# A change to a kernel

A Trainium2 kernel in raw Bass. Each change is traced through the code before it is run; then its result is given, and at the end why.

## The inputs

From the reference program:

~~~python
D_MODEL = 1024
BATCH = 1
SEQ = 256
DEPTH = 2
DEC_BATCH = 8
DEC_SEQ = 4
PAST_LEN = 2048
PAGE_SIZE = 128
MIX_WIDTH = D_MODEL
CONV_WIDTH = MIX_WIDTH // 2
CONV_K = 3
DN_HEADS = 4
DN_HEAD_DIM = (MIX_WIDTH - CONV_WIDTH) // DN_HEADS
DN_WIDTH = DN_HEADS * DN_HEAD_DIM
DN_CONV_K = 4
DN_CHUNK = 64
D_FF = 2816
N_EXPERTS = 8
TOP_K = 2
D_EXPERT = D_FF // 2
N_DENSE = (DEPTH + 1) // 2
N_MOE = DEPTH // 2
DEEPNORM_ALPHA = (2.0 * DEPTH) ** 0.25
DEEPNORM_BETA = (8.0 * DEPTH) ** -0.25
LN_EPS = 1e-5
RMS_EPS = 1e-6
OFF_CB = 0
OFF_CC = OFF_CB + CONV_WIDTH
OFF_CH = OFF_CC + CONV_WIDTH
OFF_QKV = OFF_CH + CONV_WIDTH
OFF_Z = OFF_QKV + 3 * DN_WIDTH
OFF_BETA = OFF_Z + DN_WIDTH
OFF_A = OFF_BETA + DN_HEADS
P_TOTAL = OFF_A + DN_HEADS
kernel_name = 'hymba_conv_gdn_deepnorm_adaln_step'
F32 = jnp.float32
_drawn_inputs = setup_inputs
def setup_inputs(seed: int = 0) -> dict:
    key = jax.random.key(seed)
    ks = jax.random.split(key, 32)
    nrm = jax.random.normal
    d = D_MODEL
    dt = jnp.exp(jax.random.uniform(ks[10], (DEPTH, DN_HEADS), F32, np.log(1e-3), np.log(1e-1)))
    return {
        'x_prompt': nrm(ks[0], (BATCH, SEQ, d), F32),
        'x_sample': nrm(ks[1], (DEC_BATCH, DEC_SEQ, d), F32),
        'state_conv': nrm(ks[2], (DEPTH, DEC_BATCH, CONV_K - 1, CONV_WIDTH), F32),
        'state_dn_conv': nrm(ks[3], (DEPTH, DEC_BATCH, DN_CONV_K - 1, 3 * DN_WIDTH), F32),
        'state_dn': 0.1 * nrm(ks[4], (DEPTH, DEC_BATCH, DN_HEADS, DN_HEAD_DIM, DN_HEAD_DIM), F32),
        'c_prompt': nrm(ks[5], (BATCH, d), F32),
        'c_sample': nrm(ks[6], (DEC_BATCH, d), F32),
        'w_in': nrm(ks[7], (DEPTH, d, P_TOTAL), F32) * d ** -0.5,
        'conv_w': nrm(ks[8], (DEPTH, CONV_K, CONV_WIDTH), F32) * CONV_K ** -0.5,
        'dn_conv_w': nrm(ks[9], (DEPTH, DN_CONV_K, 3 * DN_WIDTH), F32) * DN_CONV_K ** -0.5,
        'a_log': jnp.log(jax.random.uniform(ks[11], (DEPTH, DN_HEADS), F32, 1.0, 16.0)),
        'dt_bias': dt + jnp.log(-jnp.expm1(-dt)),
        'dn_norm_w': 1.0 + 0.02 * nrm(ks[12], (DEPTH, DN_HEAD_DIM), F32),
        'w_out': nrm(ks[13], (DEPTH, MIX_WIDTH, d), F32) * MIX_WIDTH ** -0.5 * DEEPNORM_BETA,
        'w_ada': nrm(ks[14], (DEPTH, d, 6 * d), F32) * d ** -0.5 * 0.2,
        'b_ada': 0.02 * nrm(ks[15], (DEPTH, 6 * d), F32),
        'ln_g': 1.0 + 0.02 * nrm(ks[16], (DEPTH, 2, d), F32),
        'ln_b': 0.02 * nrm(ks[17], (DEPTH, 2, d), F32),
        'w_ff_gate': nrm(ks[18], (N_DENSE, d, D_FF), F32) * d ** -0.5,
        'w_ff_up': nrm(ks[19], (N_DENSE, d, D_FF), F32) * d ** -0.5,
        'w_ff_down': nrm(ks[20], (N_DENSE, D_FF, d), F32) * D_FF ** -0.5 * DEEPNORM_BETA,
        'w_router': nrm(ks[21], (N_MOE, d, N_EXPERTS), F32) * d ** -0.5,
        'b_router': 0.01 * nrm(ks[22], (N_MOE, N_EXPERTS), F32),
        'w_exp_gate': nrm(ks[23], (N_MOE, N_EXPERTS, d, D_EXPERT), F32) * d ** -0.5,
        'w_exp_up': nrm(ks[24], (N_MOE, N_EXPERTS, d, D_EXPERT), F32) * d ** -0.5,
        'w_exp_down': nrm(ks[25], (N_MOE, N_EXPERTS, D_EXPERT, d), F32) * D_EXPERT ** -0.5 * DEEPNORM_BETA,
    }
def setup_inputs(seed=0):
    import zlib
    import numpy as np
    out = dict(_drawn_inputs(seed))
    spreads = {}
    factors = {'dn_norm_w': 7.359, 'b_router': 4.078}
    for name, (base, spread) in spreads.items():
        noise = np.random.default_rng([zlib.crc32(name.encode()), seed]).standard_normal(out[name].shape)
        drawn = base * np.exp(spread * noise) if base else spread * noise
        out[name] = jnp.asarray(drawn.astype(out[name].dtype))
    for name, factor in factors.items():
        out[name] = (out[name] * factor).astype(out[name].dtype)
    return out
~~~

## The kernel

This version passes the check below. Parts that the changes do not touch are left out, as marked.

~~~python
from contextlib import ExitStack
import concourse.bass as bass
from concourse import mybir
F32 = mybir.dt.float32
F32R = mybir.dt.float32r
ALU = mybir.AluOpType
ACT = mybir.ActivationFunctionType
AX_X = mybir.AxisListType.X
P = 128
D = 1024
KT = D // P
NP_ = 256
NSEQ = 8
NT = 4
NS = NSEQ * NT
N = NP_ + NS
DEPTH = 2
CW = 512
CT = CW // P
H = 4
QT = 3 * H
CK, DK = 3, 4
CE = NP_ + CK - 1 + NSEQ * (NT + CK - 1)
DE = NP_ + DK - 1 + NSEQ * (NT + DK - 1)
# ... lines 25 to 36 left out
NU = 9
DEC = 8
C1U = [1, 3, 5, 7, 8]
BLK = 2048
RAW = 6
SPLIT = 2
W_IN = [('k', 8), ('k', 9), ('q', 6), ('q', 7), ('v', 10), ('v', 11),
# ... lines 44 to 52 left out
XRAW = 8
XSPLIT = 4
# ... lines 55 to 59 left out
SLOTS = []
# ... lines 61 to 123 left out
def steps_of():
# ... lines 125 to 129 left out
    def more_ada(n=1):
        for _ in range(n):
            if ada:
                a = ada.pop(0)
                if last:
                    s.append(('adaT', *last.pop()))
                s.append(('ada', *a))
                last.append(a)
# ... lines 138 to 142 left out
    for l in range(DEPTH):
# ... lines 144 to 146 left out
        fill = [(m, t) for m in range(6, 14) for t in range(2)]
        def filler(n=1):
            for _ in range(n):
                tile(l, *fill.pop(0))
# ... lines 151 to 157 left out
        def one(*names):
            for name in names:
                s.append((name, l))
# ... lines 161 to 232 left out
        if l == 0:
            more_ada()
        filler()
        one('tokv')
        if l == 0:
            more_ada()
            filler(2)
        filler()
        one('wt')
        filler()
# ... lines 243 to 248 stand in the diff
        filler()
# ... lines 250 to 269 stand in the diff
        flush()
        if l == 1:
            more_ada()
        s += [('nu', l, 0), ('u', l, 1)]
        flush()
        if l == 0:
            s += [('ffn', l), ('lnm', l, 1)]
            more_ada()
# ... lines 278 to 286 left out
STEPS = steps_of()
# ... lines 288 to 293 left out
    one = lambda *b: {x: 1 for x in b}
# ... lines 295 to 343 left out
def positions():
    n = m = a = 0
    out = []
    for s in STEPS:
        out.append((n, m, a))
# ... lines 349 to 355 stand in the diff
UP_CB = FF // 256
UP_ROUNDS = UP_CB // 3
DOWN_K = [8, 8, 6]
FFN_BLOCKS = 2 * UP_CB + 12
# ... lines 360 to 381 stand in the diff
        _f[_b] += _k
def slot_freed(slot):
    kind, v = LOADS[max(x for x in range(len(LOADS)) if x % RAW == slot)]
    if kind == 'lo':
        return lo_of(v)
    return ("bank_full1", v) if kind == 'tile' else ("ada_used", v + 1)
M_END = FFN_BLOCKS
# ... lines 389 to 393 left out
def program(nc, ins, outs, steps=None):
    steps = STEPS if steps is None else steps
    with ExitStack() as ctx:
# ... lines 397 to 399 left out
        def S(name):
            if name not in sems:
                sems[name] = ctx.enter_context(nc.semaphore(name))
            return sems[name]
        bank = [ctx.enter_context(nc.psum_tensor(f"bank{i}", [P, 512], F32)) for i in range(8)]
        full = [S(f"bank_full{i}") for i in range(8)]
        read = [S(f"bank_read{i}") for i in range(8)]
        raw = sb("raw", [P, RAW, BLK])
        raw_at = nc.sbuf_base - 4 * RAW * BLK
        hi = [sb(f"hi{i}", [P, BLK], F32R) for i in range(SPLIT)]
        hi_at = nc.sbuf_base - 4 * SPLIT * BLK
        lo = [sb(f"lo{i}", [P, BLK], F32R) for i in range(SPLIT)]
# ... lines 412 to 414 left out
        uh_at = nc.sbuf_base - 4 * KT * N
        um_at = nc.sbuf_base
        UL = sb("UL", [P, KT, N], F32R)
        UM = nc.alloc_sbuf_tensor_at("UM", [P, KT, N], F32, offset=um_at)
# ... lines 419 to 439 left out
        small = sb("small", [P, 256])
        adas = sb("adas", [P, 512])
# ... lines 442 to 448 stand in the diff
        def at(name, off, shape, dt=F32):
            n = 1
            for x in shape[1:]:
                n *= x
            assert base + 4 * (off + n) <= limit, (name, base + 4 * (off + n) - limit)
            return nc.alloc_sbuf_tensor_at(name, shape, dt, offset=base + 4 * off)
        U = P * NU
        o = 0
        EXT_O = o; o += 4096
        QKV_O = o; o += QT * N
        CH_O = o; o += CT * CE
        Z_O = o; o += H * N
        T_O = o; o += U
# ... lines 462 to 465 left out
        R_O = o; o += 5 * P
# ... lines 467 to 470 left out
        CB_O = o; o += (4 * DE + 7) // 8 * 8
# ... lines 472 to 476 left out
        M = nc.alloc_sbuf_tensor_at("M", [P, NU, P], F32, offset=uh_at)
        MT = nc.alloc_sbuf_tensor_at("MT", [P, NU, P], F32, offset=uh_at + 4 * U)
        V = at("V", QKV_O + 2 * U, [P, NU, P])
        OT = at("OT", QKV_O, [P, H, N])
        RBO = at("RBO", QKV_O + U, [P, H, N])
        CH = at("CH", CH_O, [P, CT, CE])
        Z = at("Z", Z_O, [P, H, N])
        Tm = at("Tm", T_O, [P, NU, P])
        GS = nc.alloc_sbuf_tensor_at("GS", [P, NU, P], F32, offset=lo_at)
        TTm = at("TTm", TT_O, [P, NU, P])
# ... lines 487 to 493 stand in the diff
        SQQ = nc.alloc_sbuf_tensor_at("SQQ", [P, H, N], F32, offset=hi_at + 4 * BLK)
# ... lines 495 to 499 left out
        R = at("R", R_O, [P, 5, P])
# ... lines 501 to 504 left out
        CB = at("CB", CB_O, [P, 4, DE])
        WM = nc.alloc_sbuf_tensor_at("WM", [P, H, NSEQ, 36], F32, offset=lo_at)
        QM = nc.alloc_sbuf_tensor_at("QM", [P, H, NSEQ, 36], F32, offset=lo_at + 4 * BLK)
        X = nc.alloc_sbuf_tensor_at("X", [P, NU, P], F32, offset=hi_at)
# ... lines 509 to 515 stand in the diff
        PIN = at("PIN", 3 * D, [P, 3, P])
        CIN = at("CIN", 3 * D + 3 * P, [1 + NSEQ, D])
# ... lines 518 to 563 left out
        UG = at_m("UG", o, [P, KT, NSLOT])
# ... lines 565 to 574 left out
        HRX = nc.alloc_sbuf_tensor_at("HRX", [P, XT, WMAX], F32, offset=uh_at)
# ... lines 576 to 611 left out
        def x_lo(dve, g):
# ... lines 613 to 615 left out
            dve.tensor_tensor(lo_x[g % XRAW][:, 0:XG[g][2] * XG[g][3]], x_raw(g),
                              hi_x[g % XSPLIT][:, 0:XG[g][2] * XG[g][3]].bitcast(F32),
                              ALU.subtract).then_inc(S("x_lo_made"), 1)
# ... lines 619 to 624 left out
        def w_src(s):
            l, m = s[1], s[2]
            if s[0] == 'pt':
                c = W_IN[m][1] * 256
                return ins['w_in'][l, :, c:c + 256].rearrange("(k p) n -> p k n", p=P)
            return ins['w_out'][l, :, m * 256:m * 256 + 256].rearrange("(k p) n -> p k n", p=P)
        @block.sync
        def _(sp):
# ... lines 633 to 638 left out
            def load(dst_cols, src, kind):
                n = len(owner)
                if n >= RAW:
                    name, v = freed_by(owner[n - RAW])
                    sp.wait_ge(S(name), v)
                sp.dma_start(dst_cols, src).then_inc(S(f"raw_full{n % RAW}"), 16)
                owner.append(kind)
            def step(s, i, base):
# ... lines 647 to 672 left out
                elif k == 'ada':
                    l, c = s[1], s[2]
                    for half in range(2):
                        src = ins['w_ada'][l, half * 512:half * 512 + 512, c * 512:c * 512 + 512]
                        slot = (n + half) % RAW
# ... lines 678 to 684 stand in the diff
                    sp.dma_start(BR[:, :], ins['b_router']).then_inc(S("router_loaded"), 16)
                elif k == 'ffn':
                    wg, wu, wd = ins['w_ff_gate'][0], ins['w_ff_up'][0], ins['w_ff_down'][0]
                    def up_src(w, j):
                        return w[:, bass.ds(j * 256, 256)].rearrange("(k p) n -> p k n", p=P)
                    def dst(n, kk):
                        return raw[:, n % RAW, 0:kk * 256].rearrange("p (k n) -> p k n", k=kk)
                    for b in range(6):
                        load(dst(n + b, KT), up_src((wg, wu)[b % 2], b // 2), ('lo', m + b))
# ... lines 694 to 747 left out
        def _(pool):
            count = [0]
            def then(ins_):
                count[0] += 1
                ins_.then_inc(S("pool_step"), 1)
                pool.wait_ge(S("pool_step"), count[0])
# ... lines 754 to 808 left out
        def _(pe):
            def fill(base, b, nth=1):
                if base[b] + nth - 1 > 0:
                    pe.wait_ge(read[b], base[b] + nth - 1)
            def mm3(out, wh, wl, xh, xl, start, stop):
                pe.matmul(out, wh, xh, start=start, stop=False)
# ... lines 815 to 821 stand in the diff
                    mm = mm3(bank[b][:, 0:N], wh[:, k, t * P:t * P + P], wl[:, k, t * P:t * P + P],
                             xh[:, k, :], xl[:, k, :], start and k == 0, stop and k == kt - 1)
                return mm
            def x_tiles(b, t, g, xh, xl, start=True, stop=True):
                _, _, kk, w_ = XG[g]
                wh = hi_x[g % XSPLIT][:, 0:kk * w_].rearrange("p (k n) -> p k n", k=kk)
                wl = lo_x[g % XRAW][:, 0:kk * w_].rearrange("p (k n) -> p k n", k=kk)
                for k in range(kk):
                    mm = mm3(bank[b][:, 0:N], wh[:, k, t * P:t * P + P], wl[:, k, t * P:t * P + P],
                             xh[:, k, :], xl[:, k, :], start and k == 0, stop and k == kk - 1)
                return mm
            def slot_tiles(out, g, xh, xl, start, stop):
                _, _, kk, w_ = XG[g]
                wh = hi_x[g % XSPLIT][:, 0:kk * w_].rearrange("p (k n) -> p k n", k=kk)
                wl = lo_x[g % XRAW][:, 0:kk * w_].rearrange("p (k n) -> p k n", k=kk)
# ... lines 837 to 841 left out
            def rest_block(g):
# ... lines 843 to 850 left out
                if b < SUP:
                    ci, up, half = b // 4, b // 2 % 2, b % 2
                    x_, to = UG[:, 4 * half:4 * half + 4, SLOTS[i][1]:SLOTS[i][1] + n_], 2 * up + 1
# ... lines 854 to 861 left out
                else:
                    h, q = DOWN[b - SUP]
                    x_, to = HRX[:, 4 * q:4 * q + kk, P:P + n_], (5 if h else 7)
# ... lines 865 to 880 left out
            def mean_part(d):
                return pe.matmul(bank[6][:, 0:N], ones[:, :], xT[:, d, :], start=(d == 0), stop=(d == KT - 1))
            def sum_rows(src, b):
                return pe.matmul(bank[b][:, 0:N], ones[:, :], src, start=True, stop=True)
            def step(s, i, base):
# ... lines 886 to 910 left out
                elif k == 'ada':
# ... lines 912 to 914 left out
                    for half in range(2):
                        slot = (n + half) % RAW
                        pe.wait_ge(S(f"raw_full{slot}"), 16 * ((n + half) // RAW + 1))
# ... lines 918 to 927 left out
                elif k == 'ba':
# ... lines 929 to 931 left out
                    slot = W_SLOT['pt', l, 0]
                    w_ = raw[:, slot, :].rearrange("p (k n) -> p k n", k=KT)
                    for q in range(QTR):
# ... lines 935 to 940 left out
                        if q == 0:
                            pe.wait_ge(S(f"raw_full{slot}"), 16 * (W_TURN['pt', l, 0] + 1))
# ... lines 943 to 947 left out
                elif k == 'st_in':
# ... lines 949 to 952 left out
                    for j in range(CT):
# ... lines 954 to 956 left out
                elif k == 'ba2':
                    fill(base, 7)
# ... lines 959 to 994 stand in the diff
                    for h, b in enumerate((2, 3, 6, 7)):
# ... lines 996 to 1028 left out
                elif k == 'att' or k == 'kk':
# ... lines 1030 to 1033 left out
                    for q, b in enumerate((6, 7, 2) if k == 'att' else (3, 6, 7)):
                        fill(base, b)
                        for x, u in enumerate([4 * q + y for y in range(4)] if q < 2 else [8]):
# ... lines 1037 to 1039 left out
                            else:
                                cols = slice((u % 2) * P, (u % 2) * P + P)
# ... lines 1042 to 1177 left out
                elif k == 'ffn':
                    for b in range(6):
                        fill(base, b)
                    def up_block(r, b, first):
                        name, v = lo_of(m + b)
                        pe.wait_ge(S(name), r * 6 + v)
                        pair = b % 2
                        c = b // 2
# ... lines 1186 to 1192 stand in the diff
                                pe.wait_ge(S("u_split"), QTR * l + q + 1)
                                for t in range(2):
                                    for k in (2 * q, 2 * q + 1):
                                        mm = mm3(bank[t][:, 0:N], wh[:, k, t * P:t * P + P], wl[:, k, t * P:t * P + P],
                                                 UH[:, k, :], UL[:, k, :], k == 0, k == KT - 1)
                        else:
                            for t in range(2):
                                mm = tiles(None, 2 * pair + t, t, m + b, KT, UH, UL)
# ... lines 1201 to 1477 left out
        def _(act):
# ... lines 1479 to 1482 left out
                stores[name] = stores.get(name, 0) + 16
                act.dma_start(dst, src).then_inc(S(name), 16)
# ... lines 1485 to 1491 stand in the diff
                if g >= XSPLIT:
                    act.wait_ge(S("x_mm"), g - XSPLIT + 1)
                act.activation(hi_x[q][:, 0:XG[g][2] * XG[g][3]], x_raw(g), ACT.Copy).then_inc(S("x_hi_made"), 1)
# ... lines 1495 to 1512 left out
            def step(s, i, base):
# ... lines 1514 to 1531 left out
                elif k == 'u' and s[2] == 1:
                    for q in range(QTR):
                        act.wait_ge(S("u_made"), QTR * (2 * l + 1) + q + 1)
                        act.activation(UH[:, 2 * q:2 * q + 2, :], U32[:, 2 * q:2 * q + 2, :], ACT.Copy).then_inc(S("uh_made"), 1)
                elif k == 'xs':
                    act.wait_ge(S("u_made"), QTR * (2 * l + 1))
                    if l == 0:
                        act.activation(xT[:, :, :], xT[:, :, :], ACT.Copy, scale=ALPHA).then_inc(S("x_scaled"), 1)
                    else:
                        scale_x(XAM)
                elif k == 'ba':
# ... lines 1543 to 1554 stand in the diff
                            mm = act.copy(EXT[:, j, DS0:].rearrange("p (s t) -> p s t", s=NSEQ)[:, :, DK - 1:],
                                          bank[b][:, NP_:N].rearrange("p (s t) -> p s t", s=NSEQ))
                            mm.then_inc(read[b], 1)
                        elif what == 'z':
                            got(base, b)
                            act.activation(Z[:, (blk_ - 12) * 2 + t, :], bank[b][:, 0:N], ACT.Silu).then_inc(read[b], 1)
                        elif what == 'c':
                            got(base, b)
                            act.wait_ge(read[t], base[t])
                            act.copy(CTM[:, t, :], bank[b][:, 0:N]).then_inc(read[b], 1)
# ... lines 1565 to 1625 left out
                elif k == 'wt':
                    got(base, 2)
                    act.activation(WT[:, :, :], bank[2][:, :], ACT.Copy, scale=-1.0).then_inc(read[2], 1)
# ... lines 1629 to 1631 left out
                elif k == 'c0':
                    got(base, 7)
                    act.copy(OT[:, :, 0:P], bank[7][:, :].rearrange("p (h t) -> p h t", h=H)).then_inc(read[7], 1)
                elif k == 'c2':
                    got(base, 7)
                    act.copy(OT[:, :, P:NP_], bank[7][:, :].rearrange("p (h t) -> p h t", h=H)).then_inc(read[7], 1)
                    act.wait_ge(read[7], base[7] + 1)
                    act.wait_ge(S("o_dec"), l + 1)
                    act.activation(SQO[:, :, :], OT[:, :, :], ACT.Square).then_inc(S("o_squared"), 1)
# ... lines 1641 to 1648 left out
                elif k == 'cs_out':
                    got(base, 6)
                    act.copy(NSC[:, :], bank[6][0:18, :]).then_inc(read[6], 1)
# ... lines 1652 to 1654 left out
                elif k == 'lnm':
                    if s[2] == 0:
                        for b in (0, 1):
                            act.wait_ge(full[b], base[b])
                        if l == 0:
                            act.wait_ge(S("nst_stored"), 32)
# ... lines 1661 to 1667 left out
                elif k == 'lnv':
                    rsqrt(LNR, (7,), base, 1.0 / D, 0, "ln_rstd")
                    if s == ('lnv', 0, 0):
                        hi_part(m + 1)
                elif k == 'ffn':
                    def after(r, b):
# ... lines 1674 to 1680 stand in the diff
                                act.wait_ge(S("ffn_up_read"), c)
                            for t in range(2):
                                mm = act.activation(SG[:, t, :], bank[t][:, 0:N], ACT.Silu)
                            mm.then_inc(S("ffn_gate_read"), 1)
                        else:
                            act.wait_ge(S("hf_made"), c + 1)
                            act.activation(HH[:, bass.ds(c * 2, 2), :], HF[:, :, :], ACT.Copy).then_inc(S("hh_made"), 1)
# ... lines 1688 to 1698 left out
                elif k == 'moe':
# ... lines 1700 to 1713 left out
                    act.wait_ge(S("nst_stored"), 32 * DEPTH)
# ... lines 1715 to 1720 left out
                    for g in range(XFIRST[DENSE]):
# ... lines 1722 to 1733 left out
                        elif b < XUP:
                            act.wait_ge(S("xhf_made"), r * XCB + (j + 1))
                            act.activation(XHH[:, 2 * j:2 * j + n_t, :], XHF[:, 0:n_t, :], ACT.Copy).then_inc(S("xhh_made"), 1)
# ... lines 1737 to 1744 left out
                        if r == DENSE - 1 and b == XUP + 1:
                            w_ = SLOTS[TILES[DENSE][0]][2]
                            v = slice(SLOTS[TILES[DENSE][0]][1], SLOTS[TILES[DENSE][0]][1] + w_)
                            act.activation(UGH[:, :, 0:w_], UG[:, :, v], ACT.Copy).then_inc(S("ugh_made"), 1)
                    for g in range(XFIRST[DENSE], NX):
# ... lines 1750 to 1793 left out
                        if b == 13 and r + 1 < NE:
# ... lines 1795 to 1797 left out
                            act.activation(UGH[:, :, 0:w_], UG[:, :, v], ACT.Copy).then_inc(S("ugh_made"), 1)
                        if r == NE - 1 and b in (16, 17):
# ... lines 1800 to 1802 left out
                            act.activation(YSH[0:n_, 0, 512 * h:512 * h + 512], (SGX, HFX)[h][0:n_, 1, :],
                                           ACT.Copy).then_inc(S("ysh_made"), 1)
# ... lines 1805 to 1827 left out
        def _(dve):
            count = [0]
            count_u = [0]
            def then(ins_):
                count[0] += 1
                ins_.then_inc(S("dve_step"), 1)
                dve.wait_ge(S("dve_step"), count[0])
# ... lines 1835 to 1847 left out
            def make_u(U, fac, add, q):
# ... lines 1849 to 1853 left out
                for d_ in (2 * q, 2 * q + 1):
                    dve.tensor_scalar(U[:, d_, 0:NP_], xT[:, d_, 0:NP_], fac[:, d_, 0:1], add[:, d_, 0:1],
                                      ALU.mult, ALU.add)
                dve.wait_ge(S("u_scaled"), count_u[0])
                dve.tensor_tensor(v, v, rep(add[:, d, 1:], 3, NT), ALU.add).then_inc(S("u_made"), 1)
            def u_low(l, q):
# ... lines 1860 to 1871 stand in the diff
                k = s[0]
                l = s[1] if len(s) > 1 else 0
# ... lines 1874 to 1878 left out
                elif k == 'params':
# ... lines 1880 to 1890 left out
                    dve.nop().then_inc(S("par_made"), 1)
# ... lines 1892 to 1907 left out
                elif k == 'st_cp':
# ... lines 1909 to 1913 left out
                    dve.tensor_copy(CH[:, :, CS0:].rearrange("p j (s t) -> p j s t", s=NSEQ)[:, :, :, 0:CK - 1],
                                    bank[6][:, 24 * QT:24 * QT + 64].rearrange("p (j s t) -> p j s t", j=CT, s=NSEQ)).then_inc(read[6], 1)
                elif k == 'ba2':
# ... lines 1917 to 1927 left out
                    dve.nop().then_inc(S("ab_made"), 1)
# ... lines 1929 to 1937 left out
                elif k in ('pt', 'wo'):
                    t = s[3]
                    b = t
                    if k == 'wo':
# ... lines 1942 to 1947 left out
                        if s[2] == 3 and t == 1:
                            dve.wait_ge(read[b], base[b] + 1)
                            dve.nop().then_inc(S("x_added"), 1)
                    else:
                        what, blk_ = W_IN[s[2]]
                        if what == 'h':
# ... lines 1954 to 1962 left out
                            if j == CT - 1:
                                dve.wait_ge(read[b], base[b] + 1)
                                dve.tensor_copy(CSC[:, :, 0:2], CH[:, :, CS0 - 2:CS0])
                                then(dve.tensor_copy(CSC[:, :, 2:18].rearrange("p j (s t) -> p j s t", s=NSEQ),
                                                     CH[:, :, CS0:].rearrange("p j (s t) -> p j s t", s=NSEQ)[:, :, :, NT:]))
                                dve.nop().then_inc(S("cs_taken"), 1)
                        elif what == 'b':
                            j = blk_ * 2 + t
                            wk = lambda q: pT[:, 1, 96 + (l * CK + q) * CT + j:97 + (l * CK + q) * CT + j]
                            W_ = CE - CK + 1
                            y = YTM[:, 0:W_]
                            if j > 0:
                                dve.wait_ge(read[1 - t], base[1 - t])
# ... lines 1976 to 1981 stand in the diff
                            dve.tensor_tensor(CH[:, j, NP_:N].rearrange("p (s t) -> p s t", s=NSEQ),
                                              bank[b][:, NP_:N].rearrange("p (s t) -> p s t", s=NSEQ), ys,
# ... lines 1984 to 2012 left out
                elif k == 'gs':
# ... lines 2014 to 2017 left out
                    dve.nop().then_inc(read[2], 1)
                    dve.nop().then_inc(S("gc_made"), 1)
# ... lines 2020 to 2030 left out
                    for b in (3, 6, 7):
                        dve.nop().then_inc(read[b], 1)
# ... lines 2033 to 2066 left out
                elif k == 'kk':
# ... lines 2068 to 2078 left out
                    dve.nop().then_inc(S("m_made"), 1)
                elif k == 'tm':
# ... lines 2081 to 2084 left out
                    dve.tensor_tensor(TTm[:, :, :], rep(ident[:, :], 1, NU), TTm[:, :, :], ALU.subtract).then_inc(S("t_made"), 1)
# ... lines 2086 to 2093 left out
                elif k == 'Y':
                    b, bt, us = GRP[s[3]]
                    n_ = len(us)
                    for t_, bb in ((Tm, b), (TTm, bt)):
# ... lines 2098 to 2101 left out
                        dve.tensor_tensor(v, v, bank[bb][:, 0:n_ * P].rearrange("p (u t) -> p u t", t=P),
                                          ALU.subtract).then_inc(read[bb], 1)
# ... lines 2104 to 2113 left out
                elif k == 'c1':
# ... lines 2115 to 2118 left out
                    dve.tensor_tensor(V[:, DEC, :], bank[3][:, 0:P], WQ[:, 0, :], ALU.subtract).then_inc(read[3], 1)
# ... lines 2120 to 2122 left out
                elif k == 'c2':
                    got(base, 3)
                    dve.tensor_copy(OT[:, :, NP_:N], bank[3][:, 0:P].rearrange("p (h t) -> p h t", h=H)).then_inc(S("o_dec"), 1)
                    dve.nop().then_inc(read[3], 1)
# ... lines 2127 to 2129 left out
                        op = dve.scalar_tensor_tensor(SP[:, h, :], SP[:, h, :], EG[:, h, P - 1:P],
                                                      bank[2][:, h * P:h * P + P], ALU.mult, ALU.add)
# ... lines 2132 to 2150 stand in the diff
                    for b in (0, 1):
# ... lines 2152 to 2159 stand in the diff
                    dve.wait_ge(read[6], base[6] + 1)
                    for q in range(QTR):
                        v = xT[:, 2 * q:2 * q + 2, :]
                        dve.tensor_tensor(v, v, rep(LNM[:, :], 1, 2), ALU.subtract).then_inc(S("x_centred"), 1)
                    dve.wait_ge(S("x_centred"), QTR * (2 * l + s[2] + 1))
                elif k == 'lnv':
                    if s[2] == 0:
                        if l == 0:
                            low(SPLITS[m][0], m, 0, 0)
# ... lines 2169 to 2203 left out
                elif k == 'ffn':
                    dve.wait_ge(S("sd_stored"), 16)
                    dve.wait_ge(S("sp_stored"), 16)
                    def finish(r, c):
# ... lines 2208 to 2217 left out
                        dve.nop().then_inc(S("hf_made"), 1)
                        low(n, m, r, 2 * c + 3)
                        dve.wait_ge(S("hh_made"), j + 1)
                        dve.tensor_tensor(HL[:, bass.ds(j * 2, 2), :], HF[:, :, :], HH[:, bass.ds(j * 2, 2), :].bitcast(F32),
                                          ALU.subtract).then_inc(S("h_split"), 1)
                    for c in range(2):
                        dve.nop().then_inc(S(f"down_read{c}"), 1)
# ... lines 2225 to 2240 left out
                    dve.nop().then_inc(S("x_added"), 1)
                elif k == 'moe':
# ... lines 2243 to 2255 left out
                    dve.tensor_tensor(PR[:, :, :], lg, rep(top, 2, NE), ALU.subtract).then_inc(S("logits_shifted"), 1)
# ... lines 2257 to 2260 left out
                    dve.nop().then_inc(S("sel_made"), 1)
                    def ut_lo(x):
                        dve.wait_ge(S("uth_made"), x + 1)
                        v = slice(x // NTT * 512, x // NTT * 512 + 512)
                        dve.tensor_tensor(UTL[:, x % NTT, v], bank[x][0:TT, :], UTH[:, x % NTT, v].bitcast(F32),
                                          ALU.subtract).then_inc(S("utl_made"), 1)
# ... lines 2267 to 2320 left out
                    for g in range(XFIRST[DENSE]):
# ... lines 2322 to 2326 left out
                        if b < XUP and b % 2 == 1:
# ... lines 2328 to 2335 left out
                            dve.nop().then_inc(S("xhf_made"), 1)
                            dve.wait_ge(S("xhh_made"), r * XCB + (j + 1))
                            dve.tensor_tensor(XHL[:, 2 * j:2 * j + n_t, :], XHF[:, 0:n_t, :],
                                              XHH[:, 2 * j:2 * j + n_t, :].bitcast(F32), ALU.subtract).then_inc(S("xh_split"), 1)
# ... lines 2340 to 2350 left out
                        if r == DENSE - 1 and b == XUP + 2:
# ... lines 2352 to 2354 left out
                            dve.tensor_tensor(UGL[:, :, 0:w_], UG[:, :, v],
                                              UGH[:, :, 0:w_].bitcast(F32), ALU.subtract).then_inc(S("ugl_made"), 1)
# ... lines 2357 to 2369 left out
                    for g in range(XFIRST[DENSE], NX):
# ... lines 2371 to 2400 left out
                        if b == 14 and r + 1 < NE:
# ... lines 2402 to 2404 left out
                            dve.tensor_tensor(UGL[:, :, 0:w_], UG[:, :, v], UGH[:, :, 0:w_].bitcast(F32),
                                              ALU.subtract).then_inc(S("ugl_made"), 1)
                        if r == NE - 1 and b in (16, 17):
# ... lines 2408 to 2416 left out
                            dve.tensor_tensor(YSL[0:n_, 0, v], yf, YSH[0:n_, 0, v].bitcast(F32),
                                              ALU.subtract).then_inc(S("ysl_made"), 1)
                        elif b in (16, 17):
                            h = b - 16
                            dve.wait_ge(S("ysh_made"), 2 * rs + h + 1)
                            for t, i in enumerate(TILES[r]):
                                n_, c = SLOTS[i][2] * SPREAD[i], 512 // SPREAD[i]
                                v = slice(c * h, c * h + c)
                                dve.scalar_tensor_tensor(YSL[0:n_, t, v], bank[(4 if h else 6) + t][0:n_, 0:c],
                                                         GSL[0:n_, i:i + 1], YSH[0:n_, t, v].bitcast(F32),
                                                         ALU.mult, ALU.subtract).then_inc(S("ysl_made"), 1)
# ... lines 2428 to 2463 left out
~~~

## The check

Each version is built for the chip and then run in the instruction-level simulator with its race detector on. The run must end, and the outputs must be finite and agree with the reference within bounds. A version can fail by a data race, a semaphore race, a deadlock, NaN or inf, wrong values, a read of memory that it has not written, or a refusal by the build. The simulator fills memory that was never written with NaN and refuses most reads of bytes that still belong to an earlier tile.

## Change 1, to the kernel above

~~~diff
--- before.py
+++ after.py
@@ -243,6 +243,7 @@
         one('c0')
         filler()
         one('c1')
+        s.append(('wl', l, 0))
         if l == 0:
             more_ada()
             filler()
@@ -250,20 +251,22 @@
         one('c2')
         if l == 0:
             filler()
-        filler(len(fill) - 1)
+        filler(len(fill) - 2)
+        s.append(('wl', l, 1))
+        filler()
         one('cs_out', 'on')
         filler()
         one('og')
-        s.append(('su', l, 0))
-        for m in range(4):
-            for t in range(2):
-                s.append(('wo', l, m, t))
-            if m == 0:
-                s.append(('su', l, 1))
-            if l == 0 and m in (1, 2):
-                more_ada()
-            if m == 2:
-                one('sd_out')
+        s += [('su', l, 0), ('sm', l, 0)]
+        s += [('wo', l, 0, 0), ('wo', l, 0, 1), ('wl', l, 2)]
+        s += [('wo', l, 1, 0), ('sa', l, 0), ('wo', l, 1, 1), ('wl', l, 3)]
+        if l == 0:
+            more_ada()
+        s += [('su', l, 1), ('sm', l, 1), ('wo', l, 2, 0), ('sa', l, 1), ('wo', l, 2, 1)]
+        if l == 0:
+            more_ada()
+        one('sd_out')
+        s += [('wo', l, 3, 0), ('wo', l, 3, 1)]
         s.append(('lnm', l, 0))
         more_ada()
         s.append(('lnv', l, 0))
@@ -349,7 +352,7 @@
         if s[0] == 'ada':
             n, a = n + 2, a + 2
         elif s[0] in ('pt', 'wo') and s[3] == 0:
-            n = n + 1
+            n, m = n + 1, m + (s[0] == 'wo')
         elif s[0] == 'ffn':
             n, m = n + FFN_BLOCKS, m + FFN_BLOCKS
     return out
@@ -360,22 +363,28 @@
 POS = positions()
 W_SLOT = {_s[:3]: _p[0] % RAW for _s, _p in zip(STEPS, POS) if _s[0] in ('pt', 'wo') and _s[3] == 0}
 W_TURN = {_s[:3]: _p[0] // RAW for _s, _p in zip(STEPS, POS) if _s[0] in ('pt', 'wo') and _s[3] == 0}
+W_SPLIT = {_s[:3]: _p[1] for _s, _p in zip(STEPS, POS) if _s[0] == 'wo' and _s[3] == 0}
 SPLITS = []
 for _s, (_n, _m, _a) in zip(STEPS, POS):
+    if _s[0] == 'wo' and _s[3] == 0:
+        SPLITS.append((_n, BLK))
     if _s[0] == 'ffn':
         SPLITS += [(_n + _b, BLK) for _b in range(2 * UP_CB)]
         SPLITS += [(_n + 2 * UP_CB + _b, DOWN_K[_b % 3] * 256) for _b in range(12)]
 F0 = next(p[1] for t, p in zip(STEPS, POS) if t[0] == 'ffn')
-BY_DVE = [F0 <= x < F0 + FFN_BLOCKS for x in range(len(SPLITS))]
 def lo_of(m):
-    return ("lo_made_dve" if BY_DVE[m] else "lo_made"), BY_DVE[:m + 1].count(BY_DVE[m])
+    return "lo_made", m + 1
+def half_of(m):
+    return (m + 1) % SPLIT
 LOADS = []
 _f = [0] * 8
 for _s, (_n, _m, _a) in zip(STEPS, POS):
     if _s[0] == 'ada':
         LOADS += [('ada', _a), ('ada', _a + 1)]
-    elif _s[0] in ('pt', 'wo') and _s[3] == 0:
+    elif _s[0] == 'pt' and _s[3] == 0:
         LOADS.append(('tile', _f[1] + 1))
+    elif _s[0] == 'wo' and _s[3] == 0:
+        LOADS.append(('lo', _m))
     elif _s[0] == 'ffn':
         LOADS += [('lo', _m + _b) for _b in range(FFN_BLOCKS)]
     for _b, _k in banks_of(_s).items():
@@ -442,7 +451,7 @@
         pb = sb("pb", [P, N + P])
         KV8 = sb("KV8", [P, 2, P])
         CSC = sb("CSC", [P, CT, 2 * (1 + NSEQ)])
-        splits = sum(FFN_BLOCKS for x in steps if x[0] == 'ffn')
+        splits = F0 + FFN_BLOCKS
         base = nc.sbuf_base
         base = (base + 63) // 64 * 64
         limit = nc.sbuf_usable_end
@@ -487,7 +496,7 @@
         GI = nc.alloc_sbuf_tensor_at("GI", [P, NU, P], F32, offset=lo_at + 4 * BLK)
         U32 = at("U32", T_O, [P, KT, N])
         NST = nc.alloc_sbuf_tensor_at("NST", [3 * 9, QT * P], F32, offset=hi_at + 4 * BLK)
-        NSC = at("NSC", T_O, [2 * 9, CT * P])
+        NSC = at("NSC", QKV_O + 2 * U, [2 * 9, CT * P])
         ATT = at("ATT", ATT_O, [P, NU, P])
         RB = at("RB", ATT_O, [P, H, N])
         SIN = nc.alloc_sbuf_tensor_at("SIN", [3 * NSEQ, QT * P + CW], F32, offset=hi_at + 4 * BLK)
@@ -509,7 +518,9 @@
         SQO = at("SQO", CB_O, [P, H, N])
         EG = at("EG", EG_O, [P, 5, P])
         CTM = nc.alloc_sbuf_tensor_at("CTM", [P, 2, N], F32, offset=hi_at + 4 * U)
-        YTM = nc.alloc_sbuf_tensor_at("YTM", [P, CE], F32, offset=hi_at + 4 * (U + 2 * N))
+        YTM = at("YTM", R_O, [P, CE])
+        WIH = nc.alloc_sbuf_tensor_at("WIH", [P, KT, N], F32R, offset=uh_at)
+        WIL = at("WIL", T_O, [P, KT, N], F32R)
         XAM = at("XAM", CT_O, [P, 2, KT])
         CST = at("CST", WT_O, [P, QT, 27])
         XIN = at("XIN", 0, [P, 3, D])
@@ -678,7 +689,8 @@
                         load(raw[:, slot, :].rearrange("p (k n) -> p k n", k=4),
                              src.rearrange("(k p) n -> p k n", p=P), ('ada', a + half))
                 elif k in ('pt', 'wo') and s[3] == 0:
-                    load(raw[:, n % RAW, :].rearrange("p (k n) -> p k n", k=KT), w_src(s), ('tile', base[1] + 1))
+                    load(raw[:, n % RAW, :].rearrange("p (k n) -> p k n", k=KT), w_src(s),
+                         ('tile', base[1] + 1) if k == 'pt' else ('lo', m))
                 elif s == ('lnm', 1, 0):
                     sp.wait_ge(S("o_squared"), l + 1)
                     sp.dma_start(WR[:, :, :], ins['w_router'][0].rearrange("(k p) n -> p k n", p=P)).then_inc(S("router_loaded"), 16)
@@ -815,7 +827,7 @@
                 pe.matmul(out, wl, xh, start=False, stop=False)
                 return pe.matmul(out, wh, xl, start=False, stop=stop)
             def tiles(base, b, t, m, kt, xh, xl, start=True, stop=True, nth=1, last=True):
-                s_ = m % SPLIT
+                s_ = half_of(m)
                 wh = hi[s_][:, 0:kt * 256].rearrange("p (k n) -> p k n", k=kt)
                 wl = lo[s_][:, 0:kt * 256].rearrange("p (k n) -> p k n", k=kt)
                 for k in range(kt):
@@ -959,36 +971,42 @@
                     for c in range(3):
                         mm = pe.matmul(bank[7][:, 8 * c:8 * c + 8], pb[:, c * P:c * P + P], sel[:, 0:8], start=True, stop=True)
                     mm.then_inc(full[7], 1)
-                elif k in ('pt', 'wo'):
+                elif k == 'pt':
                     t = s[3]
                     slot = W_SLOT[s[:3]]
                     if t == 0:
                         pe.wait_ge(S(f"raw_full{slot}"), 16 * (W_TURN[s[:3]] + 1))
+                    fill(base, t)
+                    w_ = raw[:, slot, :].rearrange("p (k n) -> p k n", k=KT)
+                    for d in range(KT):
+                        mm = pe.matmul(bank[t][:, 0:N], w_[:, d, t * P:t * P + P], UM[:, d, :], start=(d == 0), stop=(d == KT - 1))
+                    mm.then_inc(full[t], 1)
+                elif k == 'wo':
+                    t = s[3]
+                    x = W_SPLIT[s[:3]]
+                    if t == 0:
+                        pe.wait_ge(S("lo_made"), x + 1)
                         if s[2] == 0:
-                            fill(base, 0)
                             fill(base, 1)
                     fill(base, t)
-                    w_ = raw[:, slot, :].rearrange("p (k n) -> p k n", k=KT)
-                    def part(t, ds):
-                        for d in ds:
-                            if k == 'pt':
-                                x_ = UM[:, d, :]
-                            else:
-                                x_ = CH[:, d, 0:N] if d < CT else OT[:, d - CT, :]
-                            mm = pe.matmul(bank[t][:, 0:N], w_[:, d, t * P:t * P + P], x_, start=(d == 0), stop=(d == KT - 1))
-                        return mm
-                    if k == 'wo' and s[2] == 0:
+                    if s[2] > 0:
+                        tiles(None, t, t, x, KT, WIH, WIL).then_inc(full[t], 1)
+                    elif t == 0:
+                        wh = hi[half_of(x)][:, :].rearrange("p (k n) -> p k n", k=KT)
+                        wl = lo[half_of(x)][:, :].rearrange("p (k n) -> p k n", k=KT)
+                        for ds in [range(CT - 1)] + [(d,) for d in range(CT - 1, KT)]:
+                            pe.wait_ge(S("w_split"), KT * l + ds[-1] + 1)
+                            for y in range(2):
+                                for d in ds:
+                                    mm = mm3(bank[y][:, 0:N], wh[:, d, y * P:y * P + P], wl[:, d, y * P:y * P + P],
+                                             WIH[:, d, :], WIL[:, d, :], d == 0, d == KT - 1)
+                                if d == KT - 1:
+                                    mm.then_inc(full[y], 1)
+                    if s[2] == 3:
                         if t == 0:
-                            part(0, range(CT))
-                            part(1, range(CT))
-                            pe.wait_ge(S("o_gated"), l + 1)
-                        part(t, range(CT, KT)).then_inc(full[t], 1)
-                    else:
-                        part(t, range(KT)).then_inc(full[t], 1)
-                    if k == 'wo' and s[2] > 0:
-                        if s[2] == 1 and t == 0:
                             fill(base, 6)
-                        mean_part(2 * s[2] + t - 2)
+                        for d in (range(4), range(4, 6))[t]:
+                            mean_part(d)
                 elif k == 'ss':
                     pe.wait_ge(S("squared"), 2 * H * l + H * (1 if s[2] == 'k' else 2))
                     sq = SQ if s[2] == 'k' else SQQ
@@ -1186,7 +1204,7 @@
                         if not (first and c == 0):
                             pe.wait_ge(S("ffn_gate_read") if pair == 0 else S("ffn_up_read"), r * 3 + c)
                         if r == 0 and b == 0 and first:
-                            s_ = m % SPLIT
+                            s_ = half_of(m)
                             wh = hi[s_][:, :].rearrange("p (k n) -> p k n", k=KT)
                             wl = lo[s_][:, :].rearrange("p (k n) -> p k n", k=KT)
                             for q in range(QTR):
@@ -1485,7 +1503,7 @@
             def hi_part(m):
                 n, cols = SPLITS[m]
                 act.wait_ge(S(f"raw_full{n % RAW}"), 16 * (n // RAW + 1))
-                act.activation(hi[m % SPLIT][:, 0:cols], raw[:, n % RAW, 0:cols], ACT.Copy).then_inc(S("hi_made"), 1)
+                act.activation(hi[half_of(m)][:, 0:cols], raw[:, n % RAW, 0:cols], ACT.Copy).then_inc(S("hi_made"), 1)
             def x_hi(g):
                 q = g % XSPLIT
                 act.wait_ge(S(f"x_full{g % XRAW}"), 16 * (g // XRAW + 1))
@@ -1543,12 +1561,25 @@
                     got(base, 7)
                     act.copy(pb[:, 0:N - NS], bank[7][:, 0:NP_])
                     act.copy(pb[:, NP_:NP_ + P].rearrange("p (h t) -> p h t", h=H), rep(bank[7][:, NP_:N], 1, H)).then_inc(read[7], 1)
+                elif k == 'wl':
+                    for b in (0, 1):
+                        act.wait_ge(full[b], base[b])
+                    if s[2] == 0:
+                        act.wait_ge(S("nst_stored"), 32 * (l + 1))
+                    hi_part(W_SPLIT['wo', l, s[2]])
+                elif k == 'og':
+                    for h in range(H):
+                        act.wait_ge(S("o_gated"), H * l + h + 1)
+                        act.activation(WIH[:, CT + h, :], OT[:, h, :], ACT.Copy).then_inc(S("w_hi"), 1)
                 elif k in ('pt', 'wo'):
                     t = s[3]
                     b = t
                     if k == 'pt':
                         what, blk_ = W_IN[s[2]]
-                        if what in 'qkv':
+                        if what == 'b':
+                            act.wait_ge(read[b], base[b] + 1)
+                            act.activation(WIH[:, blk_ * 2 + t, :], CH[:, blk_ * 2 + t, 0:N], ACT.Copy).then_inc(S("w_hi"), 1)
+                        elif what in 'qkv':
                             j = (blk_ - 6) * 2 + t
                             got(base, b)
                             act.copy(EXT[:, j, DK - 1:DK - 1 + NP_], bank[b][:, 0:NP_])
@@ -1674,7 +1705,7 @@
                         act.wait_ge(S("ffn_mm"), r * 6 + (b + 1))
                         hb = m + b + 2
                         act.wait_ge(S(f"raw_full{(n + b + 2) % RAW}"), r * 16 + 16 * ((n + b + 2) // RAW + 1))
-                        act.activation(hi[hb % SPLIT][:, :], raw[:, (n + b + 2) % RAW, :], ACT.Copy).then_inc(S("hi_made"), 1)
+                        act.activation(hi[half_of(hb)][:, :], raw[:, (n + b + 2) % RAW, :], ACT.Copy).then_inc(S("hi_made"), 1)
                         c = r * 3 + b // 2
                         if b % 2 == 0:
                             if b >= 2 or not isinstance(r, int) or r > 0:
@@ -1860,12 +1891,15 @@
                 dve.wait_ge(S("uh_made"), QTR * l + q + 1)
                 v = slice(2 * q, 2 * q + 2)
                 dve.tensor_tensor(UL[:, v, :], U32[:, v, :], UH[:, v, :].bitcast(F32), ALU.subtract).then_inc(S("u_split"), 1)
+            def w_low(l, d, x):
+                dve.wait_ge(S("w_hi"), KT * l + d + 1)
+                dve.tensor_tensor(WIL[:, d, :], x, WIH[:, d, :].bitcast(F32), ALU.subtract).then_inc(S("w_split"), 1)
             def low(n, m, r, b):
-                s_ = (m + b) % SPLIT
+                s_ = half_of(m + b)
                 cols = BLK if b < 2 * UP_CB else DOWN_K[(b - 2 * UP_CB) % 3] * 256
                 dve.wait_ge(S("hi_made"), r * 6 + (m + b + 1))
                 dve.tensor_tensor(lo[s_][:, 0:cols], raw[:, (n + b) % RAW, 0:cols],
-                                  hi[s_][:, 0:cols].bitcast(F32), ALU.subtract).then_inc(S("lo_made_dve"), 1)
+                                  hi[s_][:, 0:cols].bitcast(F32), ALU.subtract).then_inc(S("lo_made"), 1)
             dve.wait_ge(S("ident_made"), 1)
             def step(s, i, base):
                 n, m, a = POS[i]
@@ -1976,6 +2010,8 @@
                             then(dve.tensor_scalar(y, CH[:, j, 0:W_], wk(0), None, ALU.mult))
                             for q in (1, 2):
                                 then(dve.scalar_tensor_tensor(y, CH[:, j, q:q + W_], wk(q), y, ALU.mult, ALU.add))
+                            if j > 0:
+                                w_low(l, j - 1, CH[:, j - 1, 0:N])
                             got(base, b)
                             dve.tensor_tensor(CH[:, j, 0:NP_], bank[b][:, 0:NP_], y[:, 0:NP_], ALU.mult)
                             ys = YTM[:, CS0:].rearrange("p (s t) -> p s t", s=NSEQ)[:, :, 0:NT]
@@ -2132,19 +2168,25 @@
                     op.then_inc(read[2], 1)
                     dve.wait_ge(read[2], base[2] + 1)
                     dve.nop().then_inc(S("s2_made"), 1)
-                elif k == 'su':
+                elif k == 'wl':
+                    x = W_SPLIT['wo', l, s[2]]
+                    low(SPLITS[x][0], x, 0, 0)
+                elif k == 'sm':
                     q = s[2]
                     s4 = slice(4 * q, 4 * q + 4)
                     for h in range(H):
                         dec = EG[:, 4, h * NS:h * NS + NS].rearrange("p (s t) -> p s t", t=NT)[:, s4, NT - 1]
                         op = dve.tensor_tensor(SD[:, s4, h, :], SD[:, s4, h, :], rep(dec, 2, P), ALU.mult)
                     then(op)
+                elif k == 'sa':
+                    q = s[2]
+                    s4 = slice(4 * q, 4 * q + 4)
                     for h, b in enumerate((2, 3, 6, 7)):
-                        dve.wait_ge(full[b], base[b] + 1)
+                        dve.wait_ge(full[b], base[b])
                         v = SD[:, s4, h, :]
                         dve.tensor_tensor(v, v, bank[b][:, :].rearrange("p (s t) -> p s t", t=P), ALU.add).then_inc(read[b], 1)
                     if q == 1:
-                        dve.wait_ge(read[7], base[7] + 1)
+                        dve.wait_ge(read[7], base[7])
                         dve.nop().then_inc(S("sd_made"), 1)
                 elif k == 'og':
                     nw = pT[:, 1, 64 + l:65 + l]
@@ -2152,8 +2194,11 @@
                         dve.wait_ge(read[b], base[b])
                     dve.wait_ge(S("o_norm"), l + 1)
                     then(dve.scalar_tensor_tensor(OT[:, :, :], OT[:, :, :], nw, RBO[:, :, :], ALU.mult, ALU.mult))
-                    then(dve.tensor_tensor(OT[:, :, :], OT[:, :, :], Z[:, :, :], ALU.mult))
-                    dve.nop().then_inc(S("o_gated"), 1)
+                    w_low(l, CT - 1, CH[:, CT - 1, 0:N])
+                    for h in range(H):
+                        dve.tensor_tensor(OT[:, h, :], OT[:, h, :], Z[:, h, :], ALU.mult).then_inc(S("o_gated"), 1)
+                    for h in range(H):
+                        w_low(l, CT + h, OT[:, h, :])
                 elif k == 'lnm':
                     got(base, 6)
                     dve.tensor_scalar(LNM[:, :], bank[6][:, 0:N], 1.0 / D, None, ALU.mult).then_inc(read[6], 1)
~~~

### Trace

1. Hunks in order.
- Schedule: adds `wl` 0 to 3, splits `su` into `su`/`sm`/`sa`, and moves `su` 1 from after `wo` 0 to after `wo` 1.
- `positions`, `W_SPLIT`, `SPLITS`, `lo_of`, `half_of`, `LOADS`: each `wo` block becomes a split block, counted in `hi_made`/`lo_made`.
- `splits` becomes `F0 + FFN_BLOCKS`.
- `NSC` moves to `QKV_O + 2U` and `YTM` to `R_O`. `WIH` is new at `uh_at`, `WIL` at `T_O`.
- SP: the owner of a `wo` raw slot is ('lo', m).
- PE: `tiles` uses `half_of`; `wo` uses `mm3`, `w_split` and regrouped `mean_part`.
- ACT: `wl`, `og`, a `b` branch, and `half_of`.
- DVE: `w_low`, `wl`, `sm`, `sa`, and per-head `o_gated`.

2. Counts. D_FF = 2816 gives UP_CB = 11, so FFN_BLOCKS = 22 + 12 = 34. Layer 0 `wo` has m = 0..3, F0 = 4, the FFN takes 4..37, and layer 1 `wo` takes 38..41. `SPLITS` is appended in the same order, so SPLITS[38] is layer 1's first `wo`. `positions` adds at t == 0 only, after `out.append`, so `W_SPLIT` holds the pre-increment value. `lo_of(m)` = m + 1 matches one increment per `low`. The printed FFN forms add r * 6 to m-based targets, so F0 shifts both sides equally.

3. Halves. m = 0 and 38 use half 1, m = 1 and 39 half 0, m = 2 half 1, m = 3 half 0, and FFN m = 4 half 1. Six blocks per round keep the parity. The printed hi/lo writers and PE readers of the split blocks all use `half_of`.

4. Does `wl` 0 overwrite live bytes? `hi[1]` starts at `hi_at + 4*BLK`, where NST, SIN and SQQ live. `act.wait_ge(S("nst_stored"), 32 * (l + 1))` covers the NST store. The old `lnm` step already waited for 32 in layer 0, and no NST step shows in the printed tail, so the store precedes `wl` 0. SIN and SQQ serve earlier phases. `lo[1]` held GI and QM. DVE subtracts `WQ[:, 0, :]` in `c1`, before its `wl` 0; the name suggests the W and Q products were both formed by then, but the PE lines that read QM are left out. This stays a risk.

5. Does `wl` 1 overwrite CTM or YTM? `hi[0]` holds X (0..1151) and CTM (1152..1727), and formerly YTM (1728..2033). YTM now has 306 of R's 640 words, so the two remaining tiles do not touch `hi[0]`. If `b` tiles close the list (as `og` doing `w_low` for CT-1 indicates), the last CTM readers are earlier `h` tiles. ACT waits for full[0] and full[1]; the fills behind them waited through `fill` for the preceding reads. Whether R is dead by then is not printed.

6. Raw loads for `wl`. Call layer 0's `wo` 0 load n. Then `wo` 1 is n+1, ada n+2 and n+3, `wo` 2 n+4, ada n+5 and n+6, `wo` 3 n+7. `wl` 1 needs n+1, whose slot was n-5's. `wl` 2 needs n+4, freed by n-2. `wl` 3 needs n+7, freed by lo_made for n+1, which `wl` 1 produced; n+6 is freed by `wl` 0. No cycle follows. For `wl` 0, n-6 must be consumed before the engines stop. After it layer 0 loads two ada halves plus the remaining tile blocks, so three such blocks are still fine. The exact number of fillers is left out.

7. WIH spans 8*288 = 2304 words, exactly M plus MT. The first `b` tile writes it after `act.wait_ge(read[b], base[b] + 1)`, well after the inversion. UH is written in `u` only after LayerNorm consumed all `wo` banks, so WIH has been read by then.

8. WIL rows 0..3 cover 4*288 = 1152 words, exactly Tm. Rows 4..7 are written in `og`, after `o_norm`, over the next 1152 words, which U32 already spans. Their other names are left out, but the likely tenant is TTm, dead after `c1`. NSC had to leave T_O because `cs_out` runs while WIL holds convolution rows.

9. Does NSC destroy V that `su` may need? V starts at QKV_O+2U; NSC covers words 0..511 of it, and V[:, DEC] is words 1024..1151. They are disjoint. RBO ends exactly at QKV_O+2U. The prompt rows of V are read by PE up to `c2`; bank 6's fill for `cs_out` is a later PE step, and the Trainium skill's TensorE page says matmuls complete in program order. So the copy after `got(base, 6)` is safe.

10. `w_hi`/`w_split`. Tile j on DVE runs `w_low(l, j - 1, ...)`, waiting for 8l + j, which ACT raised in tile j-1 after DVE's read increment. `og` takes row 3 at 8l + 4, then rows 4..7. ACT raises those after `o_gated` at 4l + h + 1, and DVE issues all four products before waiting. There is no circular wait, and the OT write is ordered before DVE's reread through ACT.

11. PE `wo` 0. Slices are range(3), then 3..7, with waits 8l+3, 8l+4 .. 8l+8. `start` occurs only at d = 0, `stop` at d = 7, and both `full` increments come at d = 7. Both banks were acquired by `fill(base, 1)` and `fill(base, t)`. At t = 1 nothing more issues, so the counts remain one per bank.

12. `mean_part` at m = 3, t = 0 takes d = 0..3 after the read of tile (2,0), which follows (1,1) on DVE. At t = 1 it takes d = 4, 5 after the read of (2,1). The old code likewise issued 0..5 before `lnm`. `fill(base, 6)` comes after `sa` 1 has released bank 6.

13. `sa`. It sits after its `su` with only `wo`, `wl` and `sm` between, so base[b] already counts the `su` fill; dropping the +1 is right for `full` and for read[7]. `su` 1 needs `sa` 0, which precedes it on DVE. SD scaling in `sm` ends in `then`, so the `sa` add sees completed values.

14. `wl` 2 and 3 reuse. Before `wl` 2 ACT waits for full[0], full[1] of `wo` 0, which used half 1; before `wl` 3, for `wo` 1, which used half 0. DVE's `low` waits for hi_made afterwards, so the lo half is free as well. `lnm` repeats those waits before FFN block 4.

15. Legality. WIH and WIL are F32R outputs of ACT and DVE in SBUF, as UH and UL are; matmul width 288 fits one bank. `M_END = FFN_BLOCKS` stays unchanged, and `banks_of` for the new names is left out; neither shows a fault.

16. Weighing. Counts, parities, slot recycling and bank bases all close on printed lines. The riskiest new access is the early `hi[1]`/`lo[1]` write in `wl` 0: the hi side closes on `nst_stored`, while the lo side rests on QM being consumed by `c1`. If a fault exists, a race on such a reused region or a load stall is likeliest. The forecast is that the version passes.

Verdict before the run: it passes the check (chance of passing: 71 in 100).

### Result

The version passed the check. It also gave the right result on a Trainium2 chip.

## Why change 1 passed

A near version read memory that it had not written, or went out of bounds:

~~~text
RuntimeError: Attempt to read data for sbuf tensor WIL_90 (id: 85) accessed memory that's potentially conflicting with
  - NSC_66 (line 463, 
~~~

From that version to this one:

~~~diff
--- before.py
+++ after.py
@@ -497,5 +497,5 @@
         U32 = at("U32", T_O, [P, KT, N])
         NST = nc.alloc_sbuf_tensor_at("NST", [3 * 9, QT * P], F32, offset=hi_at + 4 * BLK)
-        NSC = at("NSC", T_O, [2 * 9, CT * P])
+        NSC = at("NSC", QKV_O + 2 * U, [2 * 9, CT * P])
         ATT = at("ATT", ATT_O, [P, NU, P])
         RB = at("RB", ATT_O, [P, H, N])
@@ -518,5 +518,5 @@
         SQO = at("SQO", CB_O, [P, H, N])
         EG = at("EG", EG_O, [P, 5, P])
-        CTM = at("CTM", CB_O, [P, 2, N])
+        CTM = nc.alloc_sbuf_tensor_at("CTM", [P, 2, N], F32, offset=hi_at + 4 * U)
         YTM = at("YTM", R_O, [P, CE])
         WIH = nc.alloc_sbuf_tensor_at("WIH", [P, KT, N], F32R, offset=uh_at)
@@ -1565,4 +1565,6 @@
                     for b in (0, 1):
                         act.wait_ge(full[b], base[b])
+                    if s[2] == 0:
+                        act.wait_ge(S("nst_stored"), 32 * (l + 1))
                     hi_part(W_SPLIT['wo', l, s[2]])
                 elif k == 'og':
~~~

The easiest place to break was the storage under `WIL`. `WIL` is at `T_O`, and `w_low` fills its rows 0 to 3 (4 × 288 = 1152 words) from the `b` tiles and `og`, while `cs_out` runs before `og` and has ACT write `NSC`. In the near version `NSC` was also `at("NSC", T_O, ...)`: its 512 words on 18 partitions lie on `WIL` row 0 and most of row 1. The message names exactly that pair: a read of `WIL_90` meets bytes belonging to `NSC_66`. The reader is likely the `wo` matmul taking `WIL[:, d, :]`, which the message does not name.

Here `NSC = at("NSC", QKV_O + 2 * U, ...)` puts it over words 0 to 511 of `V`, away from `WIL`, and clear of `RBO`, which ends at `QKV_O + 2 * U`. The rule comes from the message: in the simulator, the bytes of most reads must still belong to the tile read.

The other two differences, `CTM` moved into `hi[0]` and the `nst_stored` wait in `wl` 0, are not what the message shows. What either alone prevents was not run.

The trace in hindsight. The forecast was right. Step 8 decided it: `NSC` "had to leave T_O because `cs_out` runs while WIL holds convolution rows", the near version's failure. Steps 7 and 8 size `WIH` (2304 words) and `WIL` rows 0 to 3 (1152) correctly. Step 4 rested on left-out lines for the readers of `QM`, step 5 on the `b` order and `R`'s death, step 6 on the filler count, step 8 on a guess about the second tenant, and step 15 on `banks_of`. The pass settles these for the simulator, and the chip run gave the right result.

To carry over. When a change makes a buffer live earlier, list every tile name placed on any of the same bytes and check that none is written there between the new buffer's first write and last read, as with `NSC` and `WIL` at `T_O`.
